# A change to a kernel

A Trainium2 kernel in Tile for eight cores. Each change is traced through the code before it is run; then its result is given, and at the end why.

## The inputs

From the reference program:

~~~python
D_MODEL = 1024
BATCH = 1
SEQ = 512
DEPTH = 1
POOL_WINDOWS = (2, 4, 8, 16)
N_POOL_GROUPS = 4
POOL_WIDTH = D_MODEL // 2
POOL_GROUP = POOL_WIDTH // N_POOL_GROUPS
POOL_OUT_GROUP = D_MODEL // N_POOL_GROUPS
DN_HEADS = 8
DN_HEAD_DIM = 128
DN_WIDTH = DN_HEADS * DN_HEAD_DIM
CONV_K = 4
CHUNK = 64
D_FF = 4 * D_MODEL
PLE_DIM = 256
LN_EPS = 1e-5
RMS_EPS = 1e-6
L2_EPS = 1e-6
DEEPNORM_ALPHA = (2.0 * DEPTH) ** 0.25
DEEPNORM_BETA = (8.0 * DEPTH) ** -0.25
QKV_WIDTH = 3 * DN_WIDTH
IN_WIDTH = POOL_WIDTH + QKV_WIDTH + DN_WIDTH + DN_HEADS + DN_HEADS + 2 * D_MODEL
SPLIT_POINTS = (
    POOL_WIDTH,
    POOL_WIDTH + QKV_WIDTH,
    POOL_WIDTH + QKV_WIDTH + DN_WIDTH,
    POOL_WIDTH + QKV_WIDTH + DN_WIDTH + DN_HEADS,
    POOL_WIDTH + QKV_WIDTH + DN_WIDTH + 2 * DN_HEADS,
    POOL_WIDTH + QKV_WIDTH + DN_WIDTH + 2 * DN_HEADS + D_MODEL,
)
kernel_name = "hybrid_pool_gdn_deepnorm_ple"
_first_inputs = setup_float32
_narrow_inputs = setup_float32
~~~

The reference program's inputs, by name, type and shape, before any split over the cores:

~~~text
x: bfloat16 [1, 512, 1024]
p: bfloat16 [1, 1, 512, 256]
ln_in_g: bfloat16 [1024]
ln_in_b: bfloat16 [1024]
w_in: bfloat16 [1, 1024, 6672]
pool_w: bfloat16 [1, 4, 128, 256]
pool_scale: bfloat16 [1, 1024]
conv_w: bfloat16 [1, 4, 3072]
a_log: bfloat16 [1, 8]
dt_bias: bfloat16 [1, 8]
o_norm_w: bfloat16 [1, 128]
w_out: bfloat16 [1, 1024, 1024]
ln1_g: bfloat16 [1, 1024]
ln1_b: bfloat16 [1, 1024]
w_up: bfloat16 [1, 1024, 4096]
w_down: bfloat16 [1, 4096, 1024]
ple_gate_w: bfloat16 [1, 1024, 1024]
ple_proj_w: bfloat16 [1, 256, 1024]
ln2_g: bfloat16 [1, 1024]
ln2_b: bfloat16 [1, 1024]
~~~

## The kernel

This version passes the check below. Parts that the changes do not touch are left out, as marked.

~~~python
import numpy as np
import ml_dtypes
from concourse import mybir
import concourse.bass as bass
from concourse.libnrt import PhysicalAddress, get_dma_mask_from_physical, logical_to_physical_core_id
BF = mybir.dt.bfloat16
F32 = mybir.dt.float32
I32 = mybir.dt.int32
AF = mybir.ActivationFunctionType
OP = mybir.AluOpType
ALPHA = 2.0 ** 0.25
GROUPS = [list(range(8))]
# ... lines 13 to 23 left out
def _tables():
# ... lines 25 to 28 left out
    ident = (j == f).astype(np.float32)
    neg = np.where(f < j, -1e30, 0.0)
    masks = []
    for b in LEVELS:
        same = (j // (2 * b)) == (f // (2 * b))
        masks.append(np.where(same & (j % (2 * b) < b) & (f % (2 * b) >= b), -1.0, 0.0))
    hi = np.float32(np.asarray(ALPHA, np.float32).astype(bf))
    lo = np.float32(ALPHA) - hi
    cb = np.concatenate([ident, neg] + masks + [ident * hi, ident * lo], axis=1).astype(bf)
# ... lines 38 to 42 left out
    for w in (2, 4, 8, 16):
        d = f - j
        first = np.where((d >= 0) & (d < w), 1.0 / np.minimum(f + 1, w), 0.0) - ident
        rest = np.where((d >= 0) & (d < w), 1.0 / w, 0.0) - ident
        d2 = f + 128 - j
        prev = np.where((d2 >= 0) & (d2 < w), 1.0 / w, 0.0)
        band.append(np.concatenate([first, rest, prev], axis=1))
    band = np.stack(band).astype(bf)
    return cb, ft, band
class Plan:
# ... lines 53 to 55 left out
    def add(self, eng, dur, fn, deps=(), pr=5, grp=None, at=0.0):
        self.ops.append((eng, dur, fn, tuple(d for d in deps if d is not None), pr, grp, at))
        return len(self.ops) - 1
    def order(self):
# ... lines 60 to 62 left out
        for o in self.ops:
            if o[5] is not None:
                left[o[5]] = left.get(o[5], 0) + 1
        alloc, released, seq = [], {}, []
        todo = set(range(n))
        while todo:
            cand = []
            for i in todo:
                eng, dur, fn, deps, pr, grp, at = self.ops[i]
                if any(end[d] is None for d in deps):
                    continue
                t = max(free.get(eng, 0.0), at)
# ... lines 75 to 81 left out
                cand.append((t, pr - 0.6 if grp in alloc else pr, i))
# ... lines 83 to 94 left out
            eng, dur, fn, deps, pr, grp, at = self.ops[i]
            end[i] = t + dur
            free[eng] = t + dur
            if grp is not None:
                if grp not in alloc:
                    alloc.append(grp)
# ... lines 101 to 103 left out
            seq.append((t, len(seq), i))
# ... lines 105 to 111 left out
def kernel(tc, ins, outs):
    nc = tc.nc
    V, A, T, G, S = nc.vector, nc.scalar, nc.tensor, nc.gpsimd, nc.sync
# ... lines 115 to 128 left out
    def act(out, in_, func, **kw):
# ... lines 130 to 132 left out
        state["ops"].append(ins)
        return ins
    LNEXP, EXPTANH = "natural_log_exp_and_others", "exp_and_others"
    with tc.sbuf_pool(name="sb", bufs=1) as sb, tc.sbuf_pool(name="wk", bufs=2) as wk, \
# ... lines 137 to 155 left out
        def m2t(ph, shape=(128, 512), dt=F32):
            return pm.tile(list(shape), dt, name=f"m2{ph}", tag=f"m2{ph}")
# ... lines 158 to 164 left out
        def bfr(lo, shape):
            n = int(np.prod(shape[1:]))
            return shaped(bfs[:].rearrange("p a b -> p (a b)")[:, lo:lo + n], shape)
# ... lines 168 to 173 left out
        A.dma_start(out=cb[:, 0:128], in_=cb_d[:, 0:128])
        prA = sb.tile([16, 128], BF, name="prA")
        A.dma_start(out=prA[0:8, :], in_=ins["ln_in_g"].rearrange("(k p) -> k p", p=128))
        A.dma_start(out=prA[8:16, :], in_=ins["ln_in_b"].rearrange("(k p) -> k p", p=128))
# ... lines 178 to 198 left out
        A.dma_start(out=cb[:, 128:1408], in_=cb_d[:, 128:1408])
# ... lines 200 to 210 left out
        for ph in range(2):
# ... lines 212 to 214 left out
        wdn = sb.tile([128, 16, 1024], BF, name="wdn")
        wple = sb.tile([128, 2, 1024], BF, name="wple")
        def stream(dst, src):
# ... lines 218 to 220 left out
            last.append(ins_)
# ... lines 222 to 230 left out
        for k in range(16):
            stream(wdn[:, k, :], rows("w_down")[:, k, :])
        ident = cb[:, 0:128]
        neg = cb[:, 128:256]
        aI = [cb[:, 1152:1280], cb[:, 1280:1408]]
# ... lines 236 to 251 left out
        tpa = bfr(0, [128, 16])
# ... lines 253 to 272 left out
        def rsqrt(dst, x, n, v, nm, e):
            y = wk.tile([128, n], F32, name="y" + nm)
            w = wk.tile([128, n], F32, name="w" + nm)
# ... lines 276 to 295 left out
        P = Plan(3)
# ... lines 297 to 304 left out
        def pst(ph):
            if ph not in ps:
                ps[ph] = [m2t(i, (128, 4, 256), BF) for i in range(2)]
# ... lines 308 to 316 left out
        def plan_stats(t, at):
            a = None
            for h in range(2):
                a = P.add("V", 0.6, lambda h=h: V.bn_stats(sts[t][:, 6 * h:6 * h + 6], xs[t][:, 512 * h:512 * h + 512]), [a], t, at=at)
            return P.add("V", 0.08, lambda: V.bn_aggr(mv[:, t, :], sts[t][:]), [a], t)
        def plan_turn(t, rd, pr, deps=()):
# ... lines 323 to 326 left out
            def n1():
                for k in (0, 4, 1, 5, 2, 6, 3, 7):
                    T.transpose(pst(t // 2)[k // 4][:, k % 4, (t % 2) * 128:(t % 2) * 128 + 128], xn[t][:, k * 128:(k + 1) * 128], ident)
# ... lines 330 to 339 left out
        def keep():
            T.matmul(zbank[:, 256:512], wm[:, 0:128], wm[:, 0:256], start=True, stop=True)
        a0, a1 = plan_stats(0, 11.4), plan_stats(1, 12.2)
        su0 = P.add("A", 1.04, lambda: A.activation(junk[:], xs[2], AF.Identity, accum_out=su_[:, 0:1]), [], 2, at=13.0)
        ra = P.add("A", 0.43, lambda: rstd(0, 2), [a0, a1], 0)
        su1 = P.add("A", 1.04, lambda: A.activation(junk[:], xs[2], AF.Square, accum_out=su_[:, 1:2]), [su0, ra], 2)
        na = P.add("A", 0.1, lambda: act(negA[:, 0:1], ad[:, 0:1], AF.Exp), [su1], 3, at=15.0)
# ... lines 347 to 351 left out
        tg = P.add("P", 0.05, lambda: T.transpose(tpa[:], prA[:], ident[0:16, 0:16]), [], 0, at=15.2)
        gt = P.add("V", 0.08, lambda: V.tensor_copy(gbT[:], tpa[:]), [tg], 0)
        fr = {}
        def tb():
            fr["tpb"] = bfr(16, [128, 14])
            T.transpose(fr["tpb"][:], prB[:], ident[0:14, 0:14])
        tb_ = P.add("P", 0.05, tb, [gt], 1, at=17.9)
        pt_ = P.add("V", 0.08, lambda: V.tensor_copy(prT[:], fr["tpb"][:]), [tb_], 1)
        def dgk():
            for n in range(4, 8):
                V.tensor_scalar(dg[:, n, :], ident, prT[:, n:n + 1], None, OP.mult)
# ... lines 363 to 379 left out
        for i, k in enumerate((0, 4, 1, 5, 2, 6, 3, 7)):
            a = P.add("P", mm(256), lambda i=i, k=k: kproj(k, i == 0, i == 7), [a, ev[k]], 1, "kap", at=16.6)
        a = P.add("A", 0.27, lambda: A.copy(raws[1][:, 3:259], bt["kap"][:]), [a], 0, "kap")
# ... lines 383 to 393 left out
        ka = P.add("V", 0.34, lambda: V.scalar_tensor_tensor(kT[:, 0:256], fr["ke"][:], 2.0, bt["kac"][:], OP.mult, OP.mult), [kl], 0, "kac")
        for i in range(70):
            P.add("P", mm(256), keep, [], 99, at=9.1 + 0.13 * i)
        def dgq():
            for n in (0, 1, 2, 3, 8, 9, 10, 11):
                G.tensor_scalar(dg[:, n, :], ident, prT[:, n:n + 1], None, OP.mult)
# ... lines 400 to 406 left out
        def rates2(ph):
            c2 = slice(2 * ph, 2 * ph + 2)
# ... lines 409 to 411 left out
        def plan_rates(ph, deps, pr, lds=None):
# ... lines 413 to 432 left out
        def plan_decay(ph, ld, pr):
            c2 = slice(2 * ph, 2 * ph + 2)
            t = {}
            def d0():
                t["gU"] = wk.tile([128, 2, 128], F32, name="gU", tag="fa")
                for c in range(2):
                    V.tensor_scalar(t["gU"][:, c, :], ut, g[:, 2 * ph + c:2 * ph + c + 1], None, OP.mult)
            a = P.add("V", 0.4, d0, [ld], pr)
# ... lines 441 to 446 left out
            def d2():
                V.tensor_scalar(ngc[:, c2], t["gcp"][:, 0, :], -1.0, None, OP.mult)
                V.tensor_copy(kin[:, 1:4, c2], t["gcp"][:])
                t["gbm"] = wk.tile([128, 2, 128], F32, name="gbm", tag="fb")
                V.tensor_tensor(t["gbm"][:], bt[f"gb{ph}"][:].rearrange("p (c f) -> p c f", c=2), neg.unsqueeze(1).to_broadcast([128, 2, 128]), OP.add)
            c_ = P.add("V", 0.5, d2, [b], pr, f"gb{ph}")
# ... lines 453 to 457 left out
            e = P.add("A", 0.75, d3, [c_], pr)
            eb_.append(P.add("A", 0.27, lambda: act(ebc[:, ph * 256:ph * 256 + 256], bt[f"gb{ph}"][:], AF.Exp), [b, c_], pr + 2, f"gb{ph}"))
            return e
        tanhs = []
        def half_proj(acc, w, lo, n_, pr, grp, at):
            def pj(h, ks):
                for k in ks:
                    T.matmul(acc()[:, h - lo:h - lo + 256], w[:, k, :], hT[:, k, h:h + 256], start=(k == 0), stop=(k == 7))
            a = None
            for h in range(lo, lo + n_, 256):
                for q in range(2):
                    a = P.add("P", 4 * mm(256), lambda h=h, q=q: pj(h, range(4 * q, 4 * q + 4)), [a] + list((ew if h else ev).values()), pr, grp, at=at)
            return a
        def plan_conv(w, n, dst, lo, n_, pr, nm, deps=(), ld=None, at=0.0, dd_=None):
            cs = slice(lo, lo + n_)
            a = None
            gp, gc = (None, None) if nm == "k" else (nm + "p", nm + "c")
            def bank(x):
                if nm != "k":
                    return tile_of(nm + x, (128, n_))
                if "k" not in bt:
                    bt["k"] = m2t(1, (128, 2, 256))
                return bt["k"][:, "pc".index(x), :]
            a = half_proj(lambda: bank("p"), w, lo, n_, pr, gp, at)
            raw = raws[n]
            a = P.add("A", 0.48 if n_ == 512 else 0.27, lambda: A.copy(raw[:, 3 + lo:3 + lo + n_], bank("p")[:]), [a], pr, gp)
            def cv(js):
                acc = bank("c")
                for j in js:
# ... lines 487 to 494 left out
            tanhs.append(a)
            return P.add("V", 0.6 if n_ == 512 else 0.34, lambda: V.scalar_tensor_tensor(dst[:, cs], t["th"][:], 1.0, bank("c")[:], OP.add, OP.mult), [a], pr, gc)
        idb = ident.unsqueeze(1).to_broadcast([128, 2, 128])
        dms = {}
        def plan_keys(ph, kd, ed, pr):
            cs = slice(ph * 256, ph * 256 + 256)
            c2 = slice(2 * ph, 2 * ph + 2)
            t = {}
            def s0():
                t["sq"] = wk.tile([128, 256], BF, name="sqk")
                V.tensor_tensor(t["sq"][:], kT[:, cs], kT[:, cs], OP.mult)
            a = P.add("V", 0.2, s0, [kd], pr)
            def s1():
                t["KK"] = [sml([128, 128]) for _ in range(2)]
                for c in range(2):
                    sl = slice((2 * ph + c) * 128, (2 * ph + c + 1) * 128)
                    T.matmul(t["KK"][c], kT[:, sl], kT[:, sl], start=True, stop=True)
# ... lines 512 to 535 left out
            def s5():
                inv[ph] = m2t(ph, (128, 2, 2, 128))
                for c in range(2):
                    T.matmul(inv[ph][:, 0, c, :], D[:, 0, 2 * ph + c, :], ident, start=True, stop=True)
            a = P.add("P", 2 * mm(128), s5, [a], pr)
            def s6():
                y0 = wk.tile([128, 2, 2, 128], BF, name=f"yz{ph}")
# ... lines 543 to 546 left out
        def plan_level(ph, n, y, z, pr):
# ... lines 548 to 552 left out
            a = P.add("P", 2 * mm(128), l0, [y, dms.get((ph, n))], pr)
            def l1():
                t["P"] = wk.tile([128, 2, 128], BF, name=f"P{ph}")
                V.tensor_tensor(t["P"][:], inv[ph][:, 0, :, :], idb, OP.add)
# ... lines 557 to 564 left out
            def l3():
                yz[ph] = wk.tile([128, 2, 2, 128], BF, name=f"yz{ph}")
                if n < 6:
                    A.copy(yz[ph][:, 1, :, :], inv[ph][:, 1, :, :])
            y = P.add("A", 0.27 if n < 6 else 0.0, l3, [a], pr)
            def l4():
                if n % 2 != ph:
                    A.copy(yz[ph][:, 0, :, :], zt[ph])
# ... lines 573 to 584 left out
        def plan_expand(ph, deps, pr):
            t = {}
            def e0():
                t["tk"] = bfr(512 + 256 * ph, [128, 2, 128])
                for c in range(2):
                    T.transpose(t["tk"][:, c, :], kT[:, (2 * ph + c) * 128:(2 * ph + c + 1) * 128], ident)
# ... lines 591 to 599 left out
        def plan_queries(deps, ld, pr):
            a = plan_conv(w_q, 0, qT, 0, 512, pr, "q", ew.values(), ld, 20.0, dq)
            t = {}
            def q0():
                for c in range(4):
                    sl = slice(c * 128, (c + 1) * 128)
                    T.matmul(tile_of("QK", (128, 4, 128))[:, c, :], kT[:, sl], qT[:, sl], start=True, stop=True)
# ... lines 607 to 610 left out
            c_ = P.add("A", 0.53, q1, [a] + eb_, pr)
# ... lines 612 to 614 left out
            r.append(P.add("G", 1.1, lambda: G.tensor_tensor(qg[:], qT[:], ebc[:], OP.mult), [a] + eb_, pr))
# ... lines 616 to 619 left out
            d = P.add("P", 0.08, q3, [c_], pr)
            return r + [P.add("V", 0.07, lambda: V.tensor_scalar(eq[:], t["qs"], 1.28e-4, 5.12e-10, OP.mult, OP.add), [d], pr)]
# ... lines 622 to 624 left out
        def plan_gates(c, ld, pr):
            nm = f"g{c}"
            t, a = {}, None
            def g0(ks):
                acc = tile_of(nm, (128, 384))
                for k in ks:
                    T.matmul(acc[:], hT[:, k, c * 128:(c + 1) * 128], w_t[:, k, :, :].rearrange("p a f -> p (a f)"), start=(k == 0), stop=(k == 7))
            for q in range(4):
                a = P.add("P", 2 * mm(384), lambda q=q: g0((2 * q, 2 * q + 1)), [a] + list(ev.values() if c < 2 else list(ew.values()) + tanhs), pr if c < 2 else 2.5, nm, at=25.9)
            def g1():
                t["th"] = wk.tile([128, 256], BF, name="gth")
                act(t["th"][:], bt[nm][:, 0:256], AF.Tanh, scale=0.5)
# ... lines 637 to 639 left out
            def e2():
                t["th"] = wk.tile([128, 256], BF, name="gth")
                act(t["th"][:], t["e"][:], AF.Exp, scale=-1.0)
            u = P.add("A", 0.16, lambda: A.copy(uu[:, c, :], bt[nm][:, 256:384]), [a], pr, nm)
            if c < 2:
                b = P.add("A", 0.27, g1, [a, u, ld], pr, nm)
                tanhs.append(b)
# ... lines 647 to 650 left out
            def g2():
                zs = wk.tile([128, 128], BF, name="zs")
                s_, o_ = (1.0, OP.add) if c < 2 else (2.0, OP.mult)
                V.scalar_tensor_tensor(zs[:], t["th"][:, 0:128], s_, bt[nm][:, 0:128], o_, OP.mult)
                V.scalar_tensor_tensor(Gt[:, c, :], t["th"][:, 128:256], s_, zs[:], o_, OP.mult)
            return u, P.add("V", 0.41, g2, [b, u], pr, nm)
        def plan_ga(ld, pr):
# ... lines 658 to 662 left out
            tanhs.append(b)
# ... lines 664 to 666 left out
        def plan_pooled(ph, us, gad, pr, free):
# ... lines 668 to 670 left out
            def p0():
                dp = zlow
                for c in (2 * ph, 2 * ph + 1):
                    sl = slice(c * 128 - lo, c * 128 + 128 - lo)
                    T.matmul(dp[:, sl], uu[:, c, :], band[:, 0:128] if c == 0 else band[:, 128:256], start=True, stop=(c == 0))
                    if c:
                        T.matmul(dp[:, sl], uu[:, c - 1, :], band[:, 256:384], start=False, stop=True)
            a = P.add("P", 4 * mm(128), p0, us + [free], pr)
            def p1():
                t["dd"] = wk.tile([128, 256], BF, name="dd")
                A.copy(t["dd"][:], zlow)
            a = dds[ph] = P.add("A", 0.27, p1, [a], pr)
            c_ = P.add("P", mm(256), lambda: T.matmul(zlow, pw[:], t["dd"][:], start=True, stop=True), [a], pr)
            return P.add("V", 0.34, lambda: V.tensor_tensor(YA[:, lo:lo + 256], zlow, tas["ta"][:, lo:lo + 256], OP.mult), [c_, gad], pr)
        Vn = sb.tile([128, 4, 128], BF, name="Vn")
        rt = sb.tile([128, 4], F32, name="rt")
        def plan_norms(ph, d):
            c2 = slice(2 * ph, 2 * ph + 2)
# ... lines 689 to 698 left out
        def plan_values(rds, ld, pr):
            a = plan_conv(w_v, 2, vT, 0, 512, pr, "v", ew.values(), ld, 21.5, dq)
            t = {}
            def v0():
                t["tv"] = bfr(0, [128, 4, 128])
                for c in range(4):
                    T.transpose(t["tv"][:, c, :], vT[:, c * 128:(c + 1) * 128], ident)
# ... lines 706 to 710 left out
        def pool_work():
# ... lines 712 to 718 left out
            for i in range(2):
                fin.append(sb.tile([128, 8, 256], BF, name=f"fin{i}", tag=f"xf{i}"))
# ... lines 721 to 727 left out
        def embed():
            ppT = sb.tile([128, 2, 64], BF, name="ppT")
            tpp = sml([128, 2, 64], BF)
            for k in range(2):
                T.transpose(tpp[:, k, :], pp_[:, k * 128:(k + 1) * 128], ident[0:64, 0:64])
            V.tensor_copy(ppT[:], tpp[:])
            for ph in range(2):
                plp = big((128, 256))
                for k in range(2):
                    for q in range(4):
                        T.matmul(plp[32 * q:32 * q + 32, :], ppT[:, k, 32 * ph:32 * ph + 32], wple[:, k, 256 * q:256 * q + 256], start=(k == 0), stop=(k == 1), tile_position=(0, 32 * q))
# ... lines 739 to 746 left out
        def plan_chunk(c, y0d, wd, sd, dep, ln, pr):
            spd = sps.get(c - 1)
            ph, cl = c // 2, c % 2
            sl = slice(c * 128, (c + 1) * 128)
# ... lines 751 to 775 left out
            def c3():
                if c:
                    T.matmul(ot, qg[:, sl], St()[:], start=True, stop=False)
                T.matmul(ot, AT[:, c, :], t["y"][:], start=(c == 0), stop=True)
            a = P.add("P", 0.14, c3, [sd, yd, wd] + dep[0], pr + 1)
            def c4():
                so_ = wk.tile([128, 128], BF, name="so")
# ... lines 783 to 787 left out
            def c5():
                t["og"] = wk.tile([128, 128], BF, name="og")
                V.scalar_tensor_tensor(t["og"][:], ot, t["sm"][:, 1:2], Gt[:, c, :], OP.mult, OP.mult)
            a = P.add("V", 0.26, c5, [a, dep[1][c]], pr + 1)
            def c6():
                t["tr"] = (zbank if ph == 0 else smls)[:, 256 * (1 - ph):256 * (1 - ph) + 64].bitcast(BF) if cl else bfr(512 + 128 * c, [128, 128])
                marks["tr", c] = T.transpose(t["tr"], t["og"][:], ident)
            a = P.add("P", 0.08, c6, [a], pr + 1)
            m0 = mix[ph][:, 4 * cl:4 * cl + 4, :, :]
            def c7():
                V.scalar_tensor_tensor(m0[:, :, 0, :], t["tr"].rearrange("p (a f) -> p a f", a=4), hq[:], YA[:, sl].rearrange("p (a f) -> p a f", a=4), OP.mult, OP.add)
# ... lines 799 to 808 left out
        def plan_scan(ph, zd, sd, dep, kd_, vd, ln, pr):
# ... lines 810 to 822 left out
            for c in cs:
                sd, m = plan_chunk(c, [zd] + vd, wd, sd, dep, ln, pr)
                ms.append(m)
# ... lines 826 to 828 left out
        r0a, _, r0 = plan_rates(0, ev.values(), 1)
# ... lines 830 to 834 left out
        e1_ = plan_decay(1, r1, 3)
        y1, s1 = plan_keys(1, kd, e1_, 3)
        za = zb = None
        for n in range(1, 7):
            y0, za = plan_level(0, n, y0, za, 1)
            y1, zb = plan_level(1, n, y1, zb, 2)
        nd1 = plan_norms(1, s1)
        xds = plan_expand(0, [s0], 4.2), plan_expand(1, [s1], 5)
        qd = plan_queries([s0, s1, kd, ka], ld, 5)
        vd = plan_values([nd0, nd1], ld, 4)
        h1T = [None, None]
        def plan_norm(src, deps, J, n, gb, dst, tag, pr, ln=None, sums=None):
            t = {}
            w = n / 512
            def a0():
                st = wk.tile([128, 6], F32, name=f"st{tag}")
                t["mv"] = wk.tile([128, 2], F32, name=f"mv{tag}")
                V.bn_stats(st[:], src())
                V.bn_aggr(t["mv"][:], st[:])
                V.scalar_tensor_tensor(t["mv"][:, 1:2], t["mv"][:, 0:1], t["mv"][:, 0:1], t["mv"][:, 1:2], OP.mult, OP.add)
            a = P.add("V", 0.6 * w + 0.5, a0, deps, pr) if sums is None else deps[0]
            def a1():
                t["mp"] = sml([128, 2])
                T.matmul(t["mp"], J, (sums() if sums else t["mv"])[:], start=True, stop=True)
            a = P.add("P", 0.12, a1, [a], pr)
            def a2():
                t["mu"] = wk.tile([128, 2], F32, name=f"mu{tag}")
                V.tensor_copy(t["mu"][:], t["mp"])
                t["nv"] = wk.tile([128, 2], F32, name=f"nv{tag}")
                V.scalar_tensor_tensor(t["nv"][:, 0:1], t["mu"][:, 0:1], t["mu"][:, 0:1], t["mu"][:, 1:2], OP.mult, OP.subtract)
            a = P.add("V", 0.33, a2, [a], pr)
            def a3():
                act(t["nv"][:, 1:2], t["nv"][:, 0:1], AF.Ln, scale=-1.0, bias=eps5[:])
                act(t["nv"][:, 1:2], t["nv"][:, 1:2], AF.Exp, scale=-0.5)
            b = P.add("A", 0.45, a3, [a, ln], pr)
            def a4():
                t["t"] = wk.tile([128, n], F32, name=f"t{tag}", tag="fb" if n == 256 else "t1")
                V.scalar_tensor_tensor(t["t"][:], src(), t["mu"][:, 0:1], gb[:, 0, :], OP.subtract, OP.mult)
            a = P.add("V", 0.2 + 0.46 * w, a4, [a], pr)
            return b, P.add("V", 0.2 + 0.46 * w, lambda: V.scalar_tensor_tensor(dst(), t["t"][:], t["nv"][:, 1:2], gb[:, 1, :], OP.mult, OP.add), [a, b], pr)
        accs = {}
        def plan_out(ph, sc, net, pr):
            def r0(h):
                if ("o", ph) not in accs:
                    accs["o", ph] = m2t(ph)
                acc = accs["o", ph]
                for k in range(4):
                    for i in range(2):
                        T.matmul(acc[64 * h:64 * h + 64, 128 * k:128 * k + 128], hloc[:, 4 * h + k, ph, :], aI[i], start=(k == 0 and i == 0), stop=False, tile_position=(0, 64 * h))
            a = None
            if ph == 0:
                def w0():
                    if ("o", 0) not in accs:
                        accs["o", 0] = m2t(0)
                    T.matmul(accs["o", 0][:, 0:256], wm[:, 0:128], wm[:, 0:256], start=True, stop=True)
                for i in range(12):
                    a = P.add("P", mm(256), w0, [sd0, a], 98, at=54.0)
            a = P.add("P", 0.65, lambda: (r0(0), r0(1)), [sc, pool_, a], pr)
            def o0(ks):
                for k in ks:
                    for h in range(2):
                        T.matmul(accs["o", ph][64 * h:64 * h + 64, :], mT[ph][:, k, :], wout[:, k, 512 * h:512 * h + 512], start=False, stop=(k == 7), tile_position=(0, 64 * h))
            for q in range(4):
                a = P.add("P", 0.53, lambda q=q: o0((2 * q, 2 * q + 1)), [a, net], pr)
            return a
        def plan_norm1(ph, a, other, pr):
            t = {}
            def dst():
                t["h1"] = wk.tile([128, 512], BF, name="h1")
                return t["h1"][:]
            lnd, a = plan_norm(lambda: accs["o", ph][:], [a, other], J2, 512, ln1, dst, "1", pr)
            def n1():
                t["tp"] = bfr(512 * ph, (128, 4, 2, 64))
                for j in range(4):
                    T.transpose(t["tp"][:, j, :, :].rearrange("p a f -> p (a f)"), t["h1"][:, 128 * j:128 * j + 128], ident)
                ht = sb.tile([128, 2, 4, 64], BF, name=f"h1T{ph}")
                t["ht"] = ht
                h1T[ph] = ht[:].rearrange("p h j t -> p (h j) t")
            a = P.add("P", 0.27, n1, [a, emb], pr)
            src = lambda: t["tp"][:].rearrange("p j h t -> p h j t")
# ... lines 915 to 921 stand in the diff
                nm = f"up{ph}{q}"
                a = None
                def u0(m, q=q, nm=nm):
                    if not hid:
                        hids = sb.tile([128, 2, 16, 64], BF, name="hids", tag="D")
                        hid.update({i: hids[:, i, :, :] for i in range(2)})
                    mm_ = 8 * q + m
                    for k in range(8):
                        T.matmul(tile_of(nm, (128, 8, 64))[:, m, :], wup[:, k, mm_ * 128:(mm_ + 1) * 128], h1T[ph][:, k, :], start=(k == 0), stop=(k == 7))
                for m in range(8):
                    a = P.add("P", 0.27, lambda m=m, u0=u0: u0(m), [a] + deps, pr, nm, at=WUP)
                t = {}
                def u1(t=t, nm=nm):
                    t["rl"] = wk.tile([128, 8, 64], BF, name="rl")
                    A.activation(t["rl"][:], bt[nm][:], AF.Relu)
                a = P.add("A", 0.48, u1, [a], pr, nm)
                r.append(P.add("V", 0.34, lambda t=t, q=q: V.tensor_tensor(hid[ph][:, 8 * q:8 * q + 8, :], t["rl"][:], t["rl"][:], OP.mult), [a], pr))
            return r
        WUP, WDN, WG = 50.0, [51.0 + 0.8 * k for k in range(16)], [64.0 + 0.8 * k for k in range(8)]
        xo = [sb.tile([128, 256], BF, name=f"xo{i}") for i in range(2)]
# ... lines 942 to 952 stand in the diff
                    for q in range(4):
                        T.matmul(dst[32 * q:32 * q + 32, :], hid[ph][:, k, 32 * w:32 * w + 32], wdn[:, k, 256 * q:256 * q + 256], start=(w == 1 and k == 0), stop=(k == 15), tile_position=(0, 32 * q))
            a = None
            for k in range(8):
                a = P.add("P", 0.27, lambda k=k: d0(1, (2 * k, 2 * k + 1)), [a, hd_[k // 4]], pr, f"pa{ph}", at=WDN[2 * k + 1])
# ... lines 958 to 967 stand in the diff
                yield arm, arm.logical % 8, [_phys(base + r) for r in range(8)]
        def to_partner(ph):
            with tc.collective(replica_groups=GROUPS, shared_outs=[xr[ph][:]], sems=1, alternate_barrier_sems=True) as cc:
                for arm, rk, ph_ in arms():
                    d = ph_[rk ^ 1]
                    mask = get_dma_mask_from_physical(ph_[rk], d)
                    pa = PhysicalAddress.from_phys(d)
                    back = get_dma_mask_from_physical(d, ph_[rk])
                    cc.remote_dma(xr[ph][:], xo[ph][:], remote_sem=cc.sems[0], pid=pa.pnc, routing_id=pa.rid, dma_engine_mask=mask)
                    cc.wait_inc(cc.sems[0], bin(back).count("1"), acquire=[xr[ph][:]])
# ... lines 978 to 1005 stand in the diff
                act(t["th"][:], bt[f"gg{ph}"][:], AF.Tanh, scale=0.5)
            a = P.add("A", 0.27, g3, [a, l1], pr, f"gg{ph}")
            l2 = P.add("A", 1.28, lambda: table(LNEXP), [a], pr)
            def g4():
                t["z"] = wk.tile([128, 256], F32, name="z", tag="fa")
                V.scalar_tensor_tensor(t["z"][:], t["th"][:], 1.0, PL[ph], OP.add, OP.mult)
                t["mv"] = wk.tile([128, 2], F32, name="mv2")
                V.scalar_tensor_tensor(t["z"][:], t["z"][:], 1.0, t["r"][:], OP.mult, OP.add, accum_out=t["mv"][:, 0:1])
            a = P.add("V", 0.82, g4, [a, emb], pr)
            def g5():
                zq = wk.tile([128, 256], BF, name="zq", tag="th")
                V.scalar_tensor_tensor(zq[:], t["z"][:], 1.0, t["z"][:], OP.mult, OP.mult, accum_out=t["mv"][:, 1:2])
            a = P.add("V", 0.34, g5, [a], pr)
            lnd, a = plan_norm(lambda: t["z"][:], [a], J4, 256, ln2, lambda: yo[ph][:], "2", pr, l2, lambda: t["mv"])
            P.add("G", 0.1, lambda: to_first(ph), [a, pool_], pr)
            return lnd
        def to_first(ph):
            f_ = fin[ph]
            with tc.collective(replica_groups=GROUPS, shared_outs=[f_[:]], sems=1, alternate_barrier_sems=True) as cc:
                for arm, rk, ph_ in arms():
                    masks = [get_dma_mask_from_physical(p, ph_[0]) for p in ph_]
                    pa = PhysicalAddress.from_phys(ph_[0])
                    cc.remote_dma(f_[:, rk, :], yo[ph][:], remote_sem=cc.sems[0], pid=pa.pnc, routing_id=pa.rid, dma_engine_mask=masks[rk])
                    if rk == 0:
                        cc.wait_inc(cc.sems[0], sum(bin(m).count("1") for m in masks), acquire=[f_[:]])
            dst = outs[0][0, 256 * ph:256 * ph + 256, :].rearrange("(r t) (q c) -> q t r c", t=32, q=4)
            for q in range(4):
                S.dma_start(out=dst[q], in_=f_[32 * q:32 * q + 32, :, :])
        pool_ = P.add("G", 5.0, pool_work, [s1, nd1], 9)
        gd = [plan_gates(c, ld, 5) for c in range(2)]
        gad = plan_ga(ld, 4.5)
        yda = plan_pooled(0, [u for u, _ in gd], gad, 1, za)
        ln = P.add("A", 1.28, lambda: table(LNEXP), tanhs + [dds[0]], 0)
        sd0, net0 = plan_scan(0, za, None, (qd, [d for _, d in gd], [yda, hd], [u for u, _ in gd]), xds[0], vd[:2], ln, 0.4)
        gd += [plan_gates(c, ln, 2.05) for c in (2, 3)]
        ydb = plan_pooled(1, [u for u, _ in gd[1:]], gad, 1.4, yda)
        _, net1 = plan_scan(1, zb, sd0, (qd, [d for _, d in gd], [ydb, hd], [u for u, _ in gd]), xds[1], vd[2:], ln, 0.5)
        wg = []
        def stream_gate():
            wg.append(sb.tile([128, 8, 1024], BF, name="wg", tag="wf"))
            for k in range(8):
                stream(wg[0][:, k, :], rows("ple_gate_w")[:, k, :])
                after(last[-1], marks["mix", 3], SYNC)
        wgd = P.add("X9", 0.0, stream_gate, [d for _, d in gd] + qd + vd + [gad, kd, ka, net1], 0)
        def embed():
            t = {}
            def b0():
                t["ppT"] = sb.tile([128, 2, 64], BF, name="ppT")
                t["tpp"] = bfr(256, [128, 2, 64])
                for k in range(2):
                    T.transpose(t["tpp"][:, k, :], pp_[:, k * 128:(k + 1) * 128], ident[0:64, 0:64])
            a = P.add("P", 0.12, b0, vd, 3, at=54.0)
            a = P.add("V", 0.13, lambda: V.tensor_copy(t["ppT"][:], t["tpp"]), [a], 3)
            r = []
            for ph in range(2):
                def b1(ph=ph):
                    for k in range(2):
                        for q in range(4):
                            T.matmul(zbank[32 * q:32 * q + 32, 256 * ph:256 * ph + 256], t["ppT"][:, k, 32 * ph:32 * ph + 32], wple[:, k, 256 * q:256 * q + 256], start=(k == 0), stop=(k == 1), tile_position=(0, 32 * q))
                a = P.add("P", 0.4, b1, [a, ydb], 3)
            def b2():
                t["pl"] = sb.tile([128, 512], F32, name="PL")
                A.activation(t["pl"][:], zbank[:], AF.Copy, scale=0.5)
                for ph in range(2):
# ... lines 1070 to 1076 stand in the diff
        lnb_, h1_ = plan_norm1(1, po1, h0, 4)
        u0, u1 = plan_up(0, [h0, zb, pool_], 6), plan_up(1, [h1_, zb], 7)
        o0, x0 = plan_down(0, h0, u0, 8)
        l0 = plan_gate(0, o0, x0, [lna, lnb_], 2)
        o1, x1 = plan_down(1, h1_, u1, 10)
        plan_gate(1, o1, x1, [l0], 2)
        with tc.manual_schedule(engines={mybir.EngineType.DVE, mybir.EngineType.Activation, mybir.EngineType.PE}):
            P.issue()
~~~

## The check

Each version is built for the chip and then run in the instruction-level simulator with its race detector on. The run must end, and the outputs must be finite and agree with the reference within bounds. A version can fail by a data race, a semaphore race, a deadlock, NaN or inf, wrong values, a read of memory that it has not written, or a refusal by the build. The simulator fills memory that was never written with NaN and refuses most reads of bytes that still belong to an earlier tile. Tile gives a tile its slot at its first write; tiles of one tag take their slots in the order in which the code first writes them, while other ready work may be reordered; a deadlock over slots is found when the kernel is built.

## Change 1, to the kernel above

~~~diff
--- before.py
+++ after.py
@@ -915,7 +915,7 @@
             a = P.add("A", 0.27, lambda: A.copy(t["ht"][:, 0, :, :], src()[:, 0, :, :]), [a], pr)
             b = P.add("V", 0.2, lambda: V.tensor_copy(t["ht"][:, 1, :, :], src()[:, 1, :, :]), [a], pr)
             return lnd, b
-        hid = {}
+        hid, hv = {}, {}
         def plan_up(ph, deps, pr):
             r = []
             for q in range(2):
@@ -942,11 +942,15 @@
         xr = [sb.tile([128, 256], BF, name=f"xr{i}") for i in range(2)]
         def plan_down(ph, h1d, hd_, pr):
             def own0():
-                accs["d", ph] = m2t(ph, (128, 256))
+                if ph == 0:
+                    accs["d", ph] = d_ = m2t(ph, (128, 256))
+                    hv[ph] = [d_[:, 0:128], d_[:, 128:256]]
+                else:
+                    hv[ph] = [m2t(1 - j, (128, 128))[:] for j in range(2)]
                 for k in range(8):
                     for i in range(2):
                         q = k // 2
-                        T.matmul(accs["d", ph][32 * q:32 * q + 32, (k % 2) * 128:(k % 2) * 128 + 128], h1T[ph][:, k, 0:32], aI[i], start=(k % 2 == 0 and i == 0), stop=False, tile_position=(0, 32 * q))
+                        T.matmul(hv[ph][k % 2][32 * q:32 * q + 32, :], h1T[ph][:, k, 0:32], aI[i], start=(i == 0 and (ph == 1 or k % 2 == 0)), stop=False, tile_position=(0, 32 * q))
             def d0(w, ks):
                 dst = tile_of(f"pa{ph}", (128, 256)) if w else accs["d", ph]
                 for k in ks:
@@ -958,10 +962,21 @@
             x = P.add("A", 0.27, lambda: A.copy(xo[ph][:], bt[f"pa{ph}"][:]), [a], 3, f"pa{ph}")
             P.add("G", 0.1, lambda: to_partner(ph), [x], 3)
             net = P.add(f"Y{ph}", 1.7, lambda: None, [x], 3)
-            a = P.add("P", 0.3, own0, [a, h1d], pr + 1)
-            for k in range(8):
-                a = P.add("P", 0.27, lambda k=k: d0(0, (2 * k, 2 * k + 1)), [a], pr + 1)
-            return a, net
+            a = P.add("P", 0.3, own0, [a, h1d, hv.get("r")], pr + 1)
+            if ph == 0:
+                for k in range(8):
+                    a = P.add("P", 0.27, lambda k=k: d0(0, (2 * k, 2 * k + 1)), [a], pr + 1)
+                return a, net
+            def dh(j, ks):
+                for k in ks:
+                    for q in range(4):
+                        T.matmul(hv[ph][j][32 * q:32 * q + 32, :], hid[ph][:, k, 0:32], wdn[:, k, 256 * q + 128 * j:256 * q + 128 * j + 128], start=False, stop=(k == 15), tile_position=(0, 32 * q))
+            r = []
+            for j in range(2):
+                for k in range(4):
+                    a = P.add("P", 0.27, lambda j=j, k=k: dh(j, range(4 * k, 4 * k + 4)), [a], pr + 1)
+                r.append(a)
+            return r, net
         def arms():
             for arm in tc.SwitchCoreId([mybir.EngineType.Pool], n=128):
                 base = arm.logical - arm.logical % 8
@@ -978,28 +993,37 @@
         yo = [sb.tile([128, 256], BF, name=f"yo{i}") for i in range(2)]
         def plan_gate(ph, own, net, pre, pr):
             t = {}
-            def g0():
-                t["r"] = wk.tile([128, 256], BF, name="r")
-                V.tensor_tensor(t["r"][:], accs["d", ph][:], xr[ph][:], OP.add)
-            a = P.add("V", 0.34, g0, [own, net], pr)
-            def g1():
-                t["tp"] = bfr(256 * ph, (128, 2, 4, 32))
-                for j in range(2):
-                    T.transpose(t["tp"][:, j, :, :].rearrange("p a f -> p (a f)"), t["r"][:, 128 * j:128 * j + 128], ident)
-                t["rT"] = wk.tile([128, 2, 4, 32], BF, name="rT")
-            if ph:
-                for _ in range(8):
-                    P.add("P", 0.13, keep, [own], pr)
-            a = P.add("P", 0.13, g1, [a, emb], pr)
-            b = P.add("A", 0.16, lambda: A.copy(t["rT"][:, 0, :, :], t["tp"][:, 0, :, :]), [a], pr)
-            c_ = P.add("V", 0.13, lambda: V.tensor_copy(t["rT"][:, 1, :, :], t["tp"][:, 1, :, :]), [b], pr)
+            def g0(js):
+                if "r" not in t:
+                    t["r"] = wk.tile([128, 256], BF, name="r")
+                    t["tp"] = [bfr(256 * ph + 512 * j * ph + 128 * j * (1 - ph), (128, 4, 32)) for j in range(2)]
+                    t["rT"] = wk.tile([128, 2, 4, 32], BF, name="rT")
+                sl = slice(128 * js[0], 128 * js[-1] + 128)
+                V.tensor_tensor(t["r"][:, sl], hv[ph][js[0]] if ph else accs["d", ph][:], xr[ph][:, sl], OP.add)
+            def g1(js):
+                for j in js:
+                    T.transpose(t["tp"][j].rearrange("p a f -> p (a f)"), t["r"][:, 128 * j:128 * j + 128], ident)
+            def g1c(js):
+                for j in js:
+                    V.tensor_copy(t["rT"][:, j, :, :], t["tp"][j])
             def g2(ks):
                 for k in ks:
                     for q in range(4):
                         T.matmul(tile_of(f"gg{ph}", (128, 256))[32 * q:32 * q + 32, :], t["rT"][:, k % 2, k // 2, :], wg[0][:, k, 256 * q:256 * q + 256], start=(k == 0), stop=(k == 7), tile_position=(0, 32 * q))
             a = None
-            for k in range(4):
-                a = P.add("P", 0.29, lambda k=k: g2((2 * k, 2 * k + 1)), [a, b, c_, wgd], pr, f"gg{ph}", at=WG[2 * k + 1])
+            for js, o in (((0, 1), own),) if ph == 0 else (((0,), own[0]), ((1,), own[1])):
+                b = P.add("V", 0.15 + 0.1 * len(js), lambda js=js: g0(js), [o, net], pr)
+                hv["r"] = b
+                if js == (1,):
+                    for _ in range(2):
+                        P.add("P", 0.13, keep, [o], pr)
+                b = P.add("P", 0.07 * len(js), lambda js=js: g1(js), [b, emb], pr)
+                b = P.add("V", 0.15 * len(js), lambda js=js: g1c(js), [b], pr)
+                ks = [k for k in range(8) if k % 2 in js]
+                if ph:
+                    ks = ([0, 2, 4, 6], [1, 3, 5, 7])[js[0]]
+                for k in range(0, len(ks), 2):
+                    a = P.add("P", 0.29, lambda k=k, ks=ks: g2(ks[k:k + 2]), [a, b, wgd], pr, f"gg{ph}", at=WG[k + 1] if ph == 0 else 0.0)
             l1 = P.add("A", 1.28, lambda: table(EXPTANH), pre, pr)
             def g3():
                 t["th"] = wk.tile([128, 256], BF, name="th")
@@ -1070,7 +1094,7 @@
                     PL[ph] = t["pl"][:, 256 * ph:256 * ph + 256]
             r.append(P.add("A", 0.48, b2, [a], 3))
             return r[0]
-        po0, po1 = plan_out(0, sd0, net0, 2.0), None
+        po0, po1 = plan_out(0, sd0, net0, 1.3), None
         po1 = plan_out(1, po0, net1, 2.2)
         emb = embed()
         lna, h0 = plan_norm1(0, po0, None, 2.0)
~~~

### Trace

1. The diff, in order.
 - `hid, hv = {}, {}`: a new dict. It will hold the accumulator halves under 0 and 1, and a plan index under `"r"`.
 - `own0`: ph 0 keeps one `m2t(0, (128, 256))`. ph 1 takes two `(128, 128)` tiles, tags m21 (j=0) and m20 (j=1). The start flag and destination change.
 - `plan_down`: `own0` gains the dependency `hv.get("r")`. ph 1 runs `dh` by halves and returns a list of two ops.
 - `plan_gate`: `g0`, `g1`, `g1c` and `g2` run per half for ph 1. The `bfr` offsets change, and the ACT copy becomes a DVE copy. Two `keep` matmuls replace eight.
 - `plan_out(0, ...)`: priority goes from 2.0 to 1.3.

2. Start flags, ph 0. `start=(i == 0 and (ph == 1 or k % 2 == 0))` is true for i=0 at k=0,2,4,6. That is once per quadrant q=k//2, with k odd going to columns 128..255 of the same bank. The Trainium skill's PSUM page says that a first matmul clears the bits of the whole bank in the quadrants it writes. A start at odd k would therefore expose the even half to overwrite. It is false there, so odd k overwrites on clear bits and its i=1 adds.

3. Start flags, ph 1. k=0 goes to bank m21 quadrant 0 with start; k=1 goes to bank m20 quadrant 0 with start. A middle trip, k=5, is m20 quadrant 2. k=7 is m20 quadrant 3. Each bank and quadrant gets exactly one start, at i=0, and the i=1 low part adds. Each tile is padded to a bank, so no start reaches the other half. `dh` then uses `start=False` for k=0..15, and `stop` at 15.

4. Do the `dh` columns match? The whole-width form `d0` maps `wdn[:, k, 256 * q:256 * q + 256]` to columns 0..255 of quadrant q. `dh` maps `256 * q + 128 * j` onward, 128 wide, to half j. For q=3, j=1 this is 896..1023, the last columns. `own0` sends k=2q+j to half j of quadrant q: the same layout. Shapes are stationary [128,32], moving [128,128], output [32,128] at a 32-aligned column tile, all legal.

5. Does m20 still belong to ph 0 when `own0(1)` writes it? The last tile on that tag is `accs["d", 0]`, read by `g0` of ph 0. The calls run `plan_down(0)`, `plan_gate(0)`, `plan_down(1)`, so `hv["r"]` already holds the index of `g0` for ph 0 when `[a, h1d, hv.get("r")]` is evaluated. For ph 0 the value is None, and `add` drops None. Every access to the old tile (`own0`, `d0`, `g0`) is therefore issued before the new tile's first write. The slot's release then has an accessor that comes earlier in the order.

6. m21: the previous tile is `accs["o", 1]`, read by the statistics and by `a4` in `plan_norm1(1)`. `h1d` is `h1_`, the final DVE copy downstream of those. `own0(1)` depends on it.

7. Can the new dependency close a cycle? PE now waits in `own0(1)` for `g0(0)`, which waits for `xr[0]` from the partner. The partner's `xo[0]` comes from its pa0 matmuls and ACT copy. Those precede its `own0(0)`, hence its `g0(0)`, hence its `own0(1)`. Both cores can send before either can stall there. `g0(0)` needs nothing from ph 1's accumulators. No cycle.

8. Names for ph 1: `accs["d", 1]` is no longer set. Readers: `d0` takes `tile_of(...) if w else accs["d", ph]`, and ph 1 calls only w=1. `g0` takes `hv[ph][js[0]] if ph else accs["d", ph][:]`. No printed line looks up the missing key. `hid[1]` for `dh` is guaranteed because the pa chain carries both `hd_` entries.

9. `g0` per half. ph 0: js=(0,1), slice 0..255, as before. ph 1: js=(0,), slice 0..127, then (1,), slice 128..255. Each `tensor_tensor` has one PSUM input and one SBUF input, which is legal for VectorE. The half-0 read is of bank m21 while `dh(1, ...)` writes m20, so the two engines use different banks. Its dependency `own[0]` is the k=12..15 op of half 0, after which nothing writes m21.

10. `bfr` offsets: ph 0 gives 0 and 128; ph 1 gives 256 and 768. With n=128 the last end is 896. Existing uses reach 1024 (`bfr(512 * ph, (128, 4, 2, 64))` at ph 1), so the range is inside the buffer. Region 768..895 was last the `plan_norm1(1)` transposes, read by the copies ahead of `h1_`; `own0(1)` needs at least the DVE one. Is the ACT copy's read ordered against the new transpose? Both address the one tile `bfs`, and Tile tracks write-after-read on it and serializes same-bank pairs of different engines within a tensor.

11. The same tracking covers the new overlap: PE transposing half 1 into 768 while DVE copies half 0 from 256. Even if both share a bank they are accesses to one tile, so a wait is generated in issue order. Transposes overwrite and nothing accumulates there, so cleared bits cost nothing.

12. `g2`. ph 0: ks=0..7, pairs at WG[1], WG[3], WG[5], WG[7], as before. ph 1: (0,2), (4,6), then (1,3), (5,7). k=0 is first with start and k=7 last with stop. Even k reads `rT[:, 0]`, written by the first `g1c`; odd k reads `rT[:, 1]`, written by the second. Each pair depends on its own `b`, and `a` chains across halves. The lambdas bind `js`, `k` and `ks` as defaults. The weight tile is still guarded by `wgd` and Tile's tracking.

13. `keep` writes `zbank[:, 256:512]`. Could it hit the embedding before `b2` reads it? It depends on `own[1]`, behind `h1_`, and `n1` there has `[a, emb]`. `emb` is the ACT copy out of `zbank`, which closes this.

14. `g4` reads the whole of `t["r"]`; it follows `g3`, which follows all `g2` ops and so both `g0` halves. Tags r and rT take one tile per ph with two slots. `l1` of ph 1 still waits on `l0`, so the shared th and fa tags are used in the old sequence.

15. Priority 1.3: dependencies are unchanged. `accs["o", 0]` is first written after `sd0`. `accs["o", 1]` depends on `po0`, not on `zb`; could `po0` now overtake the level work on `inv[1]`? `po0` needs `net0`, and its first op follows warm-up ops held to 54.0. The levels have no such hold in the printed lines and run beside ph 0's, which must end before the scan that yields `net0`. Some level and scan lines are left out, so the margin is not fully provable, but the shift is small.

16. Weighing: no certain fault appears. The riskiest access is the ph 1 write to m20, closed by `[a, h1d, hv.get("r")]`; next is the priority shift in step 15, which could show as a slot deadlock. The forecast is that the version passes.

Verdict before the run: it passes the check (chance of passing: 86 in 100).

### Result

The version passed the check.

## Why change 1 passed

A near version read memory that it had not written, or went out of bounds:

~~~text
concourse.bass_interp.WorkerFailure: Worker process crashed during simulation: 3 (exit code 1), 5 (exit code 1), 6 (exit code 1), 7 (exit code 1), 8 (exit code 1)
Worker 3 raised RuntimeError: Attempt to read data for psum tensor m20_1987 (id: 36) accessed memory that's potentially conflicting with
- m20_1533 (line 157, id: 32)
(The other workers' errors are in this exception's `raised`, and on stderr.)
~~~

From that version to this one:

~~~diff
--- before.py
+++ after.py
@@ -951,5 +951,5 @@
                     for i in range(2):
                         q = k // 2
-                        T.matmul(hv[ph][k % 2][32 * q:32 * q + 32, :], h1T[ph][:, k, 0:32], aI[i], start=(k % 2 == 0 and i == 0), stop=False, tile_position=(0, 32 * q))
+                        T.matmul(hv[ph][k % 2][32 * q:32 * q + 32, :], h1T[ph][:, k, 0:32], aI[i], start=(i == 0 and (ph == 1 or k % 2 == 0)), stop=False, tile_position=(0, 32 * q))
             def d0(w, ks):
                 dst = tile_of(f"pa{ph}", (128, 256)) if w else accs["d", ph]
@@ -963,5 +963,5 @@
             P.add("G", 0.1, lambda: to_partner(ph), [x], 3)
             net = P.add(f"Y{ph}", 1.7, lambda: None, [x], 3)
-            a = P.add("P", 0.3, own0, [a, h1d], pr + 1)
+            a = P.add("P", 0.3, own0, [a, h1d, hv.get("r")], pr + 1)
             if ph == 0:
                 for k in range(8):
@@ -1014,4 +1014,5 @@
             for js, o in (((0, 1), own),) if ph == 0 else (((0,), own[0]), ((1,), own[1])):
                 b = P.add("V", 0.15 + 0.1 * len(js), lambda js=js: g0(js), [o, net], pr)
+                hv["r"] = b
                 if js == (1,):
                     for _ in range(2):
~~~

The fragile place is phase 1's second accumulator half. `hv[ph] = [m2t(1 - j, (128, 128))[:] for j in range(2)]` puts odd k in a new m20 tile, while phase 0 kept both halves in one bank. One start per quadrant was enough there: the PSUM page says a first matmul clears the written bits of its whole bank in the quadrants it writes, so odd k found clear bits and overwrote. That clearing reaches no other bank.

The near version kept `start=(k % 2 == 0 and i == 0)`. In phase 1 no matmul into m20 then had a start, so odd k accumulated onto bits and data of the slot's previous tile. The message says this: a read for `m20_1987` touched memory of `m20_1533`, likely `accs["d", 0]`; it names no instruction. A non-starting matmul is a read of its destination where the written bits are set.

The passing line, `start=(i == 0 and (ph == 1 or k % 2 == 0))`, gives k = 0 to 7 one start per bank and quadrant in phase 1 and still none at odd k in phase 0. The rule is the skill page's; the refusal of the read is the checker's. By that page the old flag would give finite wrong sums on a chip; not run.

The trace in hindsight. Step 3 decided it: one start per bank and quadrant in both halves. Step 16 picks the right access, the m20 write, but names the order line; the near run's message points at the start flag that step 3 had counted.

Step 7 is false in one clause. Of the pa0 matmuls and the ACT copy it says "Those precede its `own0(0)`". `own0` waits on `[a, h1d, hv.get("r")]` and the copy `x` on `[a]`, so copy and `own0` are unordered. The conclusion stands, since the copy needs nothing from `own0`.

Step 15 rested partly on left-out level and scan lines; the pass settles its slot-deadlock doubt for this build.

To carry over. When one PSUM accumulator is split over two tiles, recount the start flags per bank and quadrant: a half that relied on its neighbour's start needs its own once it has its own bank, or (trn2 only) a memset of its region to 0 with no start on any matmul there.
